# A change to a kernel

A Trainium2 kernel in Tile. Each change is traced through the code before it is run; then its result is given, and at the end why.

## The inputs

From the reference program:

~~~python
D_MODEL = 2048
BATCH = 1
SEQ = 256
DEPTH = 1
HEAD_DIM = 128
ATTN_GROUPS = ((128, 1), (512, 4), (2048, 16))
HEADS_PER_GROUP = 4
N_ATTN_HEADS = HEADS_PER_GROUP * len(ATTN_GROUPS)
ATTN_WIDTH = N_ATTN_HEADS * HEAD_DIM
ATTN_OUT_WIDTH = HEADS_PER_GROUP * HEAD_DIM
ROPE_THETA = 10000.0
POOL_WINDOWS = (2, 4, 8, 16)
POOL_GROUP_DIM = D_MODEL // 8
POOL_WIDTH = len(POOL_WINDOWS) * POOL_GROUP_DIM
N_MEM = 256
MEM_HEADS = 4
MEM_HEAD_DIM = D_MODEL // 8
MEM_WIDTH = MEM_HEADS * MEM_HEAD_DIM
N_BRANCHES = 3
IN_COLS = POOL_WIDTH + 3 * ATTN_WIDTH + MEM_WIDTH + N_BRANCHES * D_MODEL
D_FF = 5632
EPS = 1e-6
NEG = -1e30
kernel_name = "hybrid_gated_pool_dilated_mem_encoder"
_drawn_inputs = setup_inputs
def setup_inputs(seed: int = 0) -> dict:
    key = jax.random.key(seed)
    ks = iter(jax.random.split(key, 32))
    L = DEPTH
    def w(shape, fan_in):
        return jax.random.normal(next(ks), shape, jnp.float32) * fan_in ** -0.5
    def gain(shape):
        return 1.0 + 0.02 * jax.random.normal(next(ks), shape, jnp.float32)
    return {
        "x": jax.random.normal(next(ks), (BATCH, SEQ, D_MODEL), jnp.float32),
        "mem": jax.random.normal(next(ks), (BATCH, N_MEM, D_MODEL), jnp.float32),
        "positions": jnp.broadcast_to(jnp.arange(SEQ, dtype=jnp.int32), (BATCH, SEQ)),
        "ffn1_norm": gain((L, D_MODEL)),
        "ffn1_w_gate": w((L, D_MODEL, D_FF), D_MODEL),
        "ffn1_w_up": w((L, D_MODEL, D_FF), D_MODEL),
        "ffn1_w_down": w((L, D_FF, D_MODEL), D_FF),
        "mix_norm": gain((L, D_MODEL)),
        "w_in": w((L, D_MODEL, IN_COLS), D_MODEL),
        "b_gate": 0.01 * jax.random.normal(next(ks), (L, N_BRANCHES * D_MODEL), jnp.float32),
        "pool_w": w((L, len(POOL_WINDOWS), POOL_GROUP_DIM, POOL_GROUP_DIM), POOL_GROUP_DIM),
        "pool_scale": gain((L, POOL_WIDTH)),
        "mem_norm": gain((L, D_MODEL)),
        "w_mem_kv": w((L, D_MODEL, 2 * MEM_WIDTH), D_MODEL),
        "w_up_pool": w((L, POOL_WIDTH, D_MODEL), POOL_WIDTH),
        "w_up_attn": w((L, ATTN_OUT_WIDTH, D_MODEL), ATTN_OUT_WIDTH),
        "w_up_mem": w((L, MEM_WIDTH, D_MODEL), MEM_WIDTH),
        "w_out": w((L, D_MODEL, D_MODEL), D_MODEL),
        "ffn2_norm": gain((L, D_MODEL)),
        "ffn2_w_gate": w((L, D_MODEL, D_FF), D_MODEL),
        "ffn2_w_up": w((L, D_MODEL, D_FF), D_MODEL),
        "ffn2_w_down": w((L, D_FF, D_MODEL), D_FF),
        "final_norm": gain((D_MODEL,)),
    }
def setup_inputs(seed=0):
    import zlib
    import numpy as np
    out = dict(_drawn_inputs(seed))
    spreads = {}
    factors = {'ffn1_norm': 6.409,
     'mix_norm': 5.801,
     'b_gate': 35.837,
     'pool_scale': 20.088,
     'mem_norm': 35.058,
     'ffn2_norm': 25.261,
     'final_norm': 21.102}
    for name, (base, spread) in spreads.items():
        noise = np.random.default_rng([zlib.crc32(name.encode()), seed]).standard_normal(out[name].shape)
        drawn = base * np.exp(spread * noise) if base else spread * noise
        out[name] = __import__('jax').numpy.asarray(drawn.astype(out[name].dtype))
    for name, factor in factors.items():
        out[name] = (out[name] * factor).astype(out[name].dtype)
    return out
~~~

## The kernel

This version passes the check below. Parts that the changes do not touch are left out, as marked.

~~~python
from contextlib import ExitStack
import numpy as np
import concourse.bass as bass
import concourse.tile as tile
from concourse import mybir
from concourse._compat import with_exitstack
F32 = mybir.dt.float32
F32R = mybir.dt.float32r
BF16 = mybir.dt.bfloat16
I32 = mybir.dt.int32
AF = mybir.ActivationFunctionType
ALU = mybir.AluOpType
AX = mybir.AxisListType
P = 128
S = 256
T = S // P
D = 2048
KB = D // P
DFF = 5632
CW = 512
NCH = D // CW
EPS = 1e-6
NEG = -1e30
HEADS = 4
GROUPS = ((128, 1), (512, 4), (2048, 16))
WINDOWS = (2, 4, 8, 16)
POOLW = 1024
ATTNW = 1536
MEMW = 1024
C_Q = POOLW
C_K = C_Q + ATTNW
C_V = C_K + ATTNW
C_M = C_V + ATTNW
C_G = C_M + MEMW
# ... lines 35 to 42 stand in the diff
        314159265358979323846264338327950288419716939937510582097494459230781640628620899,
        10 ** 80,
    )
    rest = 1 / (2 * pi)
    parts = []
    for bits in (14, 26, 38, 50, 62):
        n = int(rest * 2 ** bits)
        parts.append(float(n) / 2.0 ** bits)
        rest -= Fraction(n, 2 ** bits)
    return parts
@with_exitstack
def tile_encoder_layer(ctx: ExitStack, tc: tile.TileContext, a: dict, out: bass.AP):
    nc = tc.nc
    sb = ctx.enter_context(tc.tile_pool(name="sb", bufs=1))
    ps = ctx.enter_context(tc.tile_pool(name="ps", bufs=1, space=bass.MemoryType.PSUM))
    count = [0]
    def nm(s):
# ... lines 60 to 66 stand in the diff
        return sb.tile(shape, dtype, tag="tmp", bufs=4, name=nm(name))
    def half_tmp(shape, dtype, name):
# ... lines 69 to 78 stand in the diff
            nc.vector.tensor_sub(lo, src, hi.bitcast(F32))
# ... lines 80 to 102 stand in the diff
        later.extend((f, soon) for f in work)
    def pop(ticks):
        due = max([k + 1 for k, (_, soon) in enumerate(later) if soon], default=0)
        n = max(-(-due // ticks), -(-len(later) // SPREAD))
        for _ in range(min(n, len(later))):
            later.pop(0)[0]()
# ... lines 109 to 120 stand in the diff
            order += [[(kb + k, t) for t in range(T)] for k in range(4)]
        if last:
            tail = sum(order[-6:], [])
            order = order[:-6] + [[x for x in tail if x[1] == t] for t in range(T)]
        W = {}
# ... lines 126 to 165 stand in the diff
        def piece(i):
            for j in range(4):
                nc.vector.transpose(to[32 * j : 32 * j + 32, :, :, i], frm[32 * i : 32 * i + 32, :, :, j])
        return [lambda i=i: piece(i) for i in range(4)]
    def transposed(src, gain=None):
        L = lslot()
        pending.add(id(L))
        y = tmp([P, 4, S], "turned")
        def split_piece(half):
            r = slice(2 * half, 2 * half + 2)
            if gain is None:
                split(L[:, 0, r], L[:, 1, r], y[:, r])
            else:
                for j in range(2 * half, 2 * half + 2):
                    split(L[:, 0, j], L[:, 1, j], y[:, j], gain[:, j : j + 1])
            if half:
                pending.discard(id(L))
        queue(*turn_pieces(y, src))
# ... lines 184 to 190 stand in the diff
    def rstd_of(ssq, nt=T, r=None):
        if r is None:
            r = rstd_tile(nt)
        v, q = small([P, nt]), small([P, nt])
        nc.vector.reduce_sum(v, ssq, axis=AX.X)
        nc.vector.tensor_scalar(v, v, 1.0 / D, EPS, op0=ALU.mult, op1=ALU.add)
        nc.scalar.activation(q, v, AF.Sqrt)
        nc.vector.reciprocal(r, q)
        nc.vector.tensor_mul(q, r, r)
        nc.vector.tensor_mul(q, q, v)
        nc.vector.tensor_scalar(q, q, -0.5, 1.5, op0=ALU.mult, op1=ALU.add)
        nc.vector.tensor_mul(r, r, q)
        return r
    def late_rstd(ssq):
        r = rstd_tile()
        queue(lambda: rstd_of(ssq, r=r))
# ... lines 207 to 271 stand in the diff
        freq = tmp([P, H], "freq")
        pos_i = sb.tile([P, T], I32, name="pos_i")
        pos = small([P, T], "pos")
        work = slot([P, 14, T * H], F32, "angle")
        hi_r = slot([P, T * H], F32R, "hi_r")
        whole = slot([P, 10, T * H], F32, "whole")
# ... lines 278 to 284 stand in the diff
            nc.vector.tensor_copy(pos, pos_i)
            for t in range(T):
                nc.vector.tensor_scalar(ang[:, t * H : (t + 1) * H], freq, pos[:, t : t + 1], None, op0=ALU.mult)
            nc.vector.tensor_copy(hi_r, ang)
            nc.vector.tensor_copy(hi, hi_r.bitcast(F32))
            nc.vector.tensor_sub(lo, ang, hi)
            for i, part in enumerate(turn_parts()):
                nc.vector.tensor_scalar(work[:, i], lo, part, None, op0=ALU.mult)
                nc.vector.tensor_scalar(work[:, 5 + i], hi, part, None, op0=ALU.mult)
        def within(m):
            nc.vector.tensor_scalar(whole, prod, m, -m, op0=ALU.add, op1=ALU.add)
            nc.vector.tensor_sub(prod, prod, whole)
        def wrap(x):
            nc.vector.tensor_scalar(whole[:, 0], x, ROUND, -ROUND, op0=ALU.add, op1=ALU.add)
            nc.vector.tensor_sub(x, x, whole[:, 0])
        def total():
            nc.vector.tensor_add(acc, work[:, 4], work[:, 9])
            wrap(acc)
            for i in (3, 8, 2, 7, 1, 6, 0, 5):
                nc.vector.tensor_add(acc, acc, work[:, i])
                wrap(acc)
        def tables():
            quarter = ang
            nc.vector.tensor_scalar_add(quarter, acc, 0.25)
            wrap(quarter)
            scale = float(np.float32(2 * np.pi))
            for t in range(T):
                c, s = quarter[:, t * H : (t + 1) * H], acc[:, t * H : (t + 1) * H]
                nc.scalar.activation(rope[:, t, 0, :H], c, AF.Sin, scale=scale)
                nc.scalar.activation(rope[:, t, 0, H:], c, AF.Sin, scale=scale)
                nc.scalar.activation(rope[:, t, 1, :H], s, AF.Sin, scale=-scale)
                nc.scalar.activation(rope[:, t, 1, H:], s, AF.Sin, scale=scale)
        return [load, angles, lambda: within(ROUND_FAR), lambda: within(ROUND), total, tables]
    mem_lhs_in = []
    mem_rstd = []
    def mem_pieces():
        ssq = ssq_tile()
        def squares(t):
            mt = slot([P, D], F32, "mem")
            nc.sync.dma_start(out=mt, in_=a["mem"][t * P : (t + 1) * P, :])
            for n in range(NCH):
                sumsq(ssq, t, n, mt[:, n * CW : (n + 1) * CW])
            if t == T - 1:
                mem_rstd.append(rstd_of(ssq))
        def operand(n):
            L = lslot()
            for f in chunk_lhs(L, a["memT"], n, g_mem):
# ... lines 332 to 347 stand in the diff
        src = X[:, :, n * CW : (n + 1) * CW]
# ... lines 349 to 355 stand in the diff
    )
    rstd2 = late_rstd(ssq2)
    def scaled_copy(dst, acc, r):
        def copy(t):
            nc.scalar.activation(dst[:, t], acc[t], AF.Copy, scale=r[:, t : t + 1])
        queue(*(lambda t=t: copy(t) for t in range(T)), soon=True)
    def scaled_split(dst, acc, r):
        def part(t):
            split(dst[:, 0, t], dst[:, 1, t], acc[t], r[:, t : t + 1])
        queue(*(lambda t=t: part(t) for t in range(T)), soon=True)
    w_in = a["w_in"]
    mem_lhs = [lslot() for _ in range(2)]
    THREE = ((1, 0), (0, 0), (0, 1))
    def mem_head(qT, kT, v, h):
        state = {}
        def scores():
            b = bank([P, T, S])
# ... lines 373 to 381 left out
            scale = 256 ** -0.5
            nc.vector.reduce_max(mx, b, axis=AX.X)
            nc.vector.tensor_scalar(mx, mx, -scale, None, op0=ALU.mult)
            p = half_tmp([P, T, S], F32, "pm")
            for t in range(T):
                nc.scalar.activation(
                    p[:, t], b[:, t], AF.Exp, bias=mx[:, t : t + 1], scale=scale, accum_out=den[:, t : t + 1]
                )
            nc.vector.reciprocal(den, den)
            for t in range(T):
                nc.vector.tensor_scalar(p[:, t], p[:, t], den[:, t : t + 1], None, op0=ALU.mult)
            state["p"] = p
        def turn(i):
            if i == 0:
                state["y"] = half_tmp([P, 2, S], F32, "pmT")
                state["turn"] = turn_pieces(state["y"], state["p"])
            state["turn"][i]()
        def values(L):
            y = state["y"]
            pT = tmp([P, 2, 2, S], "pTs", F32R)
            split(pT[:, 0], pT[:, 1], y)
            b = bank([P, 2, S])
# ... lines 404 to 412 left out
            split(L[:, 0, j : j + 2], L[:, 1, j : j + 2], b)
        return scores, turn, values
    for n in range(2):
        acc = gemm(mem_lhs_in, a["w_mem_kv"], 0, n * CW)
        s = tmp([P, T, CW], "km")
        scaled_copy(s, acc, mem_rstd[0])
        kT = transposed(s)
        acc = gemm(mem_lhs_in, a["w_mem_kv"], 0, MEMW + n * CW)
        v = slot([P, 2, T, CW], F32R, "vm")
        scaled_split(v, acc, mem_rstd[0])
        acc = gemm(lhs_mix, w_in, 0, C_M + n * CW)
        s = tmp([P, T, CW], "qm")
        scaled_copy(s, acc, rstd2)
        qT = transposed(s)
        pending.add(id(mem_lhs[n]))
        heads = [mem_head(qT, kT, v, h) for h in range(2)]
        turns = [[lambda i=i, turn=turn: turn(i) for i in range(4)] for _, turn, _ in heads]
        values = [lambda values=values, n=n: values(mem_lhs[n]) for _, _, values in heads]
        queue(heads[0][0])
        queue(*turns[0])
        queue(heads[1][0], values[0])
        queue(*turns[1])
        queue(values[1])
        queue(lambda n=n: pending.discard(id(mem_lhs[n])))
    band = slot([P, 4, T, S], F32R, "band")
    band_f = slot([P, 4, T, S], F32, "band_f")
    nc.sync.dma_start(out=band_f, in_=a["band"])
    def convert_band(g):
        nc.scalar.activation(band[:, g : g + 2], band_f[:, g : g + 2], AF.Copy)
    queue(*(lambda g=g: convert_band(g) for g in (0, 2)))
    pool_lhs = [lslot(), lslot()]
    def pooling(n, u):
        inv = tmp([P, 2, S], "inv")
        nc.sync.dma_start(out=inv, in_=a["inv_count"][:, 2 * n : 2 * n + 2, :])
        pw_f = tmp([P, 4, S], "pool_w")
# ... lines 448 to 450 left out
        pw = lslot()
        split(pw[:, 0], pw[:, 1], pw_f)
        pooled = lslot()
        for g in range(2):
            b = bank([P, 2, S])
            for cb in range(2):
                c = (2 * g + cb) * P
                for kb in range(T):
                    for part in (1, 0):
                        nc.tensor.matmul(
                            b[:, cb], u[:, part, kb, c : c + P], band[:, 2 * n + g, kb],
                            start=kb == 0 and part == 1, stop=kb == T - 1 and part == 0,
                        )
            m = tmp([P, 2, S], "mean")
            nc.vector.tensor_mul(m, b, inv[:, g].unsqueeze(1).to_broadcast([P, 2, S]))
            r = slice(2 * g, 2 * g + 2)
            split(pooled[:, 0, r], pooled[:, 1, r], m)
        L = pool_lhs[n]
        for g in range(2):
            b = bank([P, 2, S])
            for db in range(2):
                for cb in range(2):
                    j = 2 * g + cb
                    c = slice(db * P, (db + 1) * P)
# ... lines 475 to 479 left out
            for db in range(2):
                j = 2 * g + db
                s = pool_scale[:, 4 * n + j : 4 * n + j + 1]
                split(L[:, 0, j], L[:, 1, j], b[:, db], s)
    for n in range(2):
        pending.add(id(pool_lhs[n]))
        acc = gemm(lhs_mix, w_in, 0, n * CW)
        u = slot([P, 2, T, CW], F32R, "u")
        scaled_split(u, acc, rstd2)
        queue(lambda n=n, u=u: pooling(n, u))
        queue(lambda n=n: pending.discard(id(pool_lhs[n])))
    merged = [slot([P, T, 2 * CW], F32, "merged") for _ in range(2)]
# ... lines 492 to 498 stand in the diff
        acc = gemm(lhs_mix, w_in, 0, C_G + i * D + n * CW)
        g = tmp([P, T, CW], "gate")
        def gate(t, acc=acc):
            nc.vector.scalar_tensor_tensor(
                g[:, t], acc[t], rstd2[:, t : t + 1], bg, op0=ALU.mult, op1=ALU.add
            )
            nc.scalar.activation(g[:, t], g[:, t], AF.Sigmoid)
        queue(*(lambda t=t: gate(t) for t in range(T)), soon=True)
        if beside is not None:
            queue(beside)
        y = gemm(lhs, w_up, 0, n * CW)
        m = merged_chunk(n)
        def merge(t):
            if first:
                nc.vector.tensor_mul(m[:, t], y[t], g[:, t])
            else:
                nc.vector.tensor_mul(g[:, t], y[t], g[:, t])
                nc.vector.tensor_add(m[:, t], m[:, t], g[:, t])
        queue(*(lambda t=t: merge(t) for t in range(T)), soon=True)
    for n in range(NCH):
        gated(0, n, pool_lhs, a["w_up_pool"], True)
    def scale_rope():
        for t in range(T):
            nc.vector.tensor_scalar(rope[:, t], rope[:, t], rstd2[:, t : t + 1], None, op0=ALU.mult)
# ... lines 523 to 529 stand in the diff
            r = tmp([P, T, CW], "rot")
            s = tmp([P, T, CW], "swap")
            def rotate(t, acc=acc, r=r, s=s):
                src = acc[t].rearrange("p (h d) -> p h d", h=HEADS)
                rt = r[:, t].rearrange("p (h d) -> p h d", h=HEADS)
                st = s[:, t].rearrange("p (h d) -> p h d", h=HEADS)
                cos, sin = rope[:, t, 0], rope[:, t, 1]
                nc.vector.tensor_mul(rt, src, cos.unsqueeze(1).to_broadcast([P, HEADS, P]))
                nc.vector.tensor_mul(
                    st[:, :, :H], src[:, :, H:], sin[:, :H].unsqueeze(1).to_broadcast([P, HEADS, H])
                )
                nc.vector.tensor_mul(
                    st[:, :, H:], src[:, :, :H], sin[:, H:].unsqueeze(1).to_broadcast([P, HEADS, H])
                )
                nc.vector.tensor_add(r[:, t], r[:, t], s[:, t])
            queue(*(lambda t=t, f=rotate: f(t) for t in range(T)), soon=True)
            queue(*turn_pieces(qkT[g][:, sel], r))
        acc = gemm(lhs_mix, w_in, 0, C_V + g * CW)
        scaled_copy(values[g], acc, rstd2)
    attn_lhs = [lslot()]
    def scores(h, state):
        p = tmp([P, T, 2 * S], "p")
        for t in range(T):
            b = bank([P, 2 * S])
            blk = slice(t * P, (t + 1) * P)
            nc.tensor.matmul(b[:, :S], qkT[0][:, 0, h, blk], qkT[0][:, 1, h], start=True, stop=True)
            for g in (1, 2):
                c = S + (g - 1) * P
# ... lines 558 to 560 left out
            nc.vector.tensor_add(p[:, t], b, mask[:, t])
        mx, den = small([P, T]), small([P, T])
        scale = 128 ** -0.5
        nc.vector.reduce_max(mx, p, axis=AX.X)
        nc.vector.tensor_scalar(mx, mx, -scale, None, op0=ALU.mult)
        for t in range(T):
            nc.scalar.activation(
                p[:, t], p[:, t], AF.Exp, bias=mx[:, t : t + 1], scale=scale, accum_out=den[:, t : t + 1]
            )
        nc.vector.reciprocal(den, den)
        for t in range(T):
            nc.vector.tensor_scalar(p[:, t], p[:, t], den[:, t : t + 1], None, op0=ALU.mult)
        state["pT"] = tmp([P, 4, S], "pT")
        state["turn"] = turn_pieces(state["pT"], p)
    def mix_values(h, pT):
        b = bank([P, S])
        cols = slice(h * P, (h + 1) * P)
        for mb in range(T):
            nc.tensor.matmul(b, values[0][:, mb, cols], pT[:, mb], start=mb == 0, stop=False)
        for g in (1, 2):
            for t in range(T):
                blk = slice(t * P, (t + 1) * P)
                nc.tensor.matmul(
                    b[:, blk], values[g][:, t, cols], pT[:, 1 + g, blk], start=False, stop=g == 2 and t == T - 1
                )
        split(attn_lhs[0][:, 0, h], attn_lhs[0][:, 1, h], b)
    for n in range(NCH):
        state = {}
        queue(lambda h=n, state=state: scores(h, state))
        queue(*(lambda i=i, state=state: state["turn"][i]() for i in range(4)))
        gated(2, n, mem_lhs, a["w_up_mem"], False, lambda h=n, state=state: mix_values(h, state["pT"]))
    pending.add(id(attn_lhs[0]))
    queue(lambda: pending.discard(id(attn_lhs[0])))
    merged_lhs = []
# ... lines 595 to 601 stand in the diff
        xs = X[:, :, n * CW : (n + 1) * CW]
        def residual(t, n=n, acc=acc, xs=xs):
# ... lines 604 to 618 stand in the diff
            nc.scalar.activation(one, ssq4[:, 0, :1], AF.Sqrt)
        if n == NCH - 1:
            r = rstd_of(ssq4[:, t : t + 1], 1)
            rows = slice(t * P, (t + 1) * P)
            for c0, c1, c2 in ((0, 640, 1024), (1024, 1664, 2048)):
                nc.vector.tensor_scalar(XG[t][:, c0:c1], XG[t][:, c0:c1], r, None, op0=ALU.mult)
                nc.scalar.activation(XG[t][:, c1:c2], XG[t][:, c1:c2], AF.Copy, scale=r)
                (nc.scalar if c0 else nc.sync).dma_start(out=out[rows, c0:c2], in_=XG[t][:, c0:c2])
    ffn(lhs3, [rstd3], a["ffn2_w_gate"], a["ffn2_w_up"], a["ffn2_w_down"], after2)
    flush()
_MATRICES = [
    "ffn1_w_gate", "ffn1_w_up", "ffn1_w_down", "w_in", "w_mem_kv",
    "w_up_pool", "w_up_attn", "w_up_mem", "w_out", "ffn2_w_gate", "ffn2_w_up", "ffn2_w_down",
]
def _token_order():
    r = np.arange(16).reshape(4, 4).T.reshape(-1)
    return (r[:, None] + 16 * np.arange(S // 16)).reshape(-1)
def _constants():
    i = _token_order()
    blocks = i.reshape(T, P)
    near = np.abs(blocks[:, :, None] - i) <= GROUPS[0][0] // 2
    apart = blocks[:, :, None] - blocks[:, None, :]
    keep = np.concatenate([near] + [apart % dil == 0 for _, dil in GROUPS[1:]], axis=2)
    mask = np.where(keep, 0.0, NEG).astype(np.float32).transpose(1, 0, 2)
    bands, counts = [], []
    for w in WINDOWS:
        lo, hi = np.clip(i - w // 2, 0, S), np.clip(i + w // 2 + 1, 0, S)
        inside = (i[:, None] >= lo) & (i[:, None] < hi)
        bands.append(inside - (hi - lo) * np.eye(S))
        counts.append(hi - lo)
    band = np.stack(bands).astype(np.float32).reshape(4, T, P, S).transpose(2, 0, 1, 3)
    inv = np.float32(1) / np.stack(counts).astype(np.float32)
    freq = np.float32(10000.0) ** (-np.arange(64, dtype=np.float32) / np.float32(64))
    return {
        "mask": mask,
        "band": band,
        "inv_count": np.broadcast_to(inv, (P, 4, S)),
        "freq": np.broadcast_to(freq.astype(np.float32), (P, 64)),
    }
def kernel(**inputs):
    import concourse.bacc as _bacc
    from concourse.bass_utils import run_bass_kernel_spmd as _run
    i = {k: np.asarray(v) for k, v in inputs.items()}
    order = _token_order()
    x = i["x"][0][order]
    def columns(v):
        return v.reshape(-1, P).T
    def blocks(v):
        return v.reshape(S, KB, P).transpose(2, 1, 0)
    def tiles(w):
        k, n = w.shape
        w = w.reshape(k // CW, 4, P, n // CW, CW).transpose(3, 0, 2, 1, 4)
        return w.reshape(n // CW, k // CW, P, 4 * CW)
    arrays = {
        "x": x,
        "xT": blocks(x),
        "mem": i["mem"][0],
        "memT": blocks(i["mem"][0]),
        "positions": i["positions"][0][order].reshape(T, P).T,
# ... lines 678 to 680 left out
        "final_norm": i["final_norm"].reshape(1, D),
    }
    for k in _MATRICES:
        arrays[k] = tiles(i[k][0])
# ... lines 685 to 687 left out
    arrays = {f"in_{k}": np.ascontiguousarray(v) for k, v in arrays.items()}
    nc = _bacc.Bacc("TRN2", target_bir_lowering=False, num_devices=1)
    args = {
        k[3:]: nc.dram_tensor(k, v.shape, mybir.dt.from_np(v.dtype), kind="ExternalInput").ap()
        for k, v in arrays.items()
    }
    out = nc.dram_tensor("out", (S, D), F32, kind="ExternalOutput").ap()
# ... lines 695 to 700 left out
~~~

## The check

Each version is built for the chip and then run in the instruction-level simulator with its race detector on. The run must end, and the outputs must be finite and agree with the reference within bounds. A version can fail by a data race, a semaphore race, a deadlock, NaN or inf, wrong values, a read of memory that it has not written, or a refusal by the build. The simulator fills memory that was never written with NaN and refuses most reads of bytes that still belong to an earlier tile. Tile gives a tile its slot at its first write; tiles of one tag take their slots in the order in which the code first writes them, while other ready work may be reordered; a deadlock over slots is found when the kernel is built.

## Change 1, to the kernel above

~~~diff
--- before.py
+++ after.py
@@ -35,8 +35,11 @@
 ROUND = 1.5 * 2.0 ** 23
 ROUND_FAR = 1.5 * 2.0 ** 33
 WARM = 9
-SPREAD = 16
-QUARTERS = {1: (0,), 2: (1,), 3: (2, 3)}
+SPREAD = 32
+SEVEN = (0, 2, 5)
+OPENING = (1, 0, 3, 2, 4, 5, 6, 7)
+QUARTERS = {3: (0,), 2: (1,), 4: (2,), 5: (3,)}
+PARTS = ((0, 2), (2, 5), (5, 8), (8, 11))
 def turn_parts():
     from fractions import Fraction
     pi = Fraction(
@@ -60,7 +63,7 @@
         count[0] += 1
         return f"{s}{count[0]}"
     def slot(shape, dtype=F32, name="slot"):
-        return sb.tile(shape, dtype, tag="slot", bufs=13, name=nm(name))
+        return sb.tile(shape, dtype, tag="slot", bufs=14, name=nm(name))
     def lslot():
         return slot([P, 2, 4, S], F32R, "lhs")
     def tmp(shape, name="tmp", dtype=F32):
@@ -69,10 +72,15 @@
         return sb.tile(shape, dtype, tag="half", bufs=2, name=nm(name))
     def small(shape, name="sm"):
         return sb.tile(shape, F32, tag="small", bufs=10, name=nm(name))
-    def acc_tile():
-        return ps.tile([P, T, CW], F32, tag="acc", bufs=2, name=nm("acc"))
-    def bank(shape):
-        return ps.tile(shape, F32, tag="bank", bufs=4, name=nm("bank"))
+    def psum(i, shape, name="bank"):
+        return ps.tile(shape, F32, tag=f"p{i}", bufs=1, name=nm(name))
+    turn = {"acc": 0, "bank": 0}
+    def acc_banks(sets=((0, 1), (2, 3))):
+        turn["acc"] += 1
+        return [psum(i, [P, CW], "acc") for i in sets[turn["acc"] % len(sets)]]
+    def bank(shape, among=(4, 5, 6, 7)):
+        turn["bank"] += 1
+        return psum(among[turn["bank"] % len(among)], shape)
     def split(hi, lo, src, scale=None):
         if scale is None:
             nc.scalar.activation(hi, src, AF.Copy)
@@ -80,23 +88,44 @@
         else:
             nc.scalar.activation(hi, src, AF.Copy, scale=scale)
             nc.vector.scalar_tensor_tensor(lo, src, scale, hi.bitcast(F32), op0=ALU.mult, op1=ALU.subtract)
-    def weights(w, row, col, piece=4, beside=()):
+    def operands():
+        return [sb.tile([P, 4, CW], F32R, tag=tag, bufs=2, name=nm(tag)) for tag in ("wh", "wl")]
+    def weights(w, row, col):
         wf = sb.tile([P, 4, CW], F32, tag="wf", bufs=3, name=nm("wf"))
-        block = w[col // CW, row // CW].rearrange("p (k c) -> p k c", k=4)
+        nc.sync.dma_start(out=wf, in_=w[col // CW, row // CW].rearrange("p (k c) -> p k c", k=4))
+        wh, wl = operands()
+        for r in (slice(0, 2), slice(2, 4)):
+            split(wh[:, r], wl[:, r], wf[:, r])
+        return wh, wl
+    def pair_weights(w, cols, j, seven, piece=2, beside=()):
+        wf = sb.tile([P, 4, CW], F32, tag="wf", bufs=3, name=nm("wf"))
         beside = list(beside)
-        halves = [
-            [sb.tile([P, 2, CW], F32R, tag=tag, bufs=4, name=nm(tag)) for tag in ("wh", "wl")] for _ in range(2)
-        ]
-        for k in range(0, 4, piece):
-            if beside:
-                beside.pop(0)()
-            nc.sync.dma_start(out=wf[:, k : k + piece], in_=block[:, k : k + piece])
-            step = min(piece, 2)
-            for j in range(k, k + piece, step):
-                wh, wl = halves[j // 2]
-                r = slice(j % 2, j % 2 + step)
-                split(wh[:, r], wl[:, r], wf[:, j : j + step])
-        return halves
+        wh, wl = operands()
+        raw = 3 if seven else 4
+        for n in range(2):
+            block = w[n][cols[n] // CW, j // 2].rearrange("p (k c) -> p k c", k=4)
+            for k in range(0, 2, piece):
+                if beside:
+                    beside.pop(0)()
+                r = slice(2 * n + k, 2 * n + k + piece)
+                nc.sync.dma_start(out=wf[:, r], in_=block[:, 2 * (j % 2) + k : 2 * (j % 2) + k + piece])
+                if piece < 2:
+                    split(wh[:, r], wl[:, r], wf[:, r])
+        if not seven:
+            if piece == 2:
+                for r in (slice(0, 2), slice(2, 4)):
+                    split(wh[:, r], wl[:, r], wf[:, r])
+            return wh, wl
+        sums = slot([P, 4, CW], F32, "sums")
+        nc.vector.tensor_add(sums[:, 0:2], wf[:, 1:3], wf[:, 3:4].to_broadcast([P, 2, CW]))
+        nc.vector.tensor_add(sums[:, 2], sums[:, 0], wf[:, 2])
+        nc.vector.tensor_add(sums[:, 3], sums[:, 2], wf[:, 0])
+        th, tl = slot([P, 4, CW], F32R, "sumsh"), slot([P, 4, CW], F32R, "sumsl")
+        for r in (slice(0, 2), slice(2, 4)):
+            nc.scalar.activation(th[:, r], sums[:, r], AF.Copy)
+        nc.vector.tensor_sub(tl, sums, th.bitcast(F32))
+        split(wh[:, :3], wl[:, :3], wf[:, :3])
+        return wh, wl, th, tl
     later = []
     pending = set()
     def queue(*work, soon=False):
@@ -109,12 +138,8 @@
     def flush():
         while later:
             later.pop(0)[0]()
-    def gemm(lhs, w, row, col, before=None, piece=None, last=False):
-        if last:
-            parts = [bank([P, CW]) for _ in range(T)]
-        else:
-            acc = acc_tile()
-            parts = [acc[:, t] for t in range(T)]
+    def gemm(lhs, w, row, col, last=False, sets=((0, 1), (2, 3))):
+        parts = acc_banks(sets)
         n = 4 * len(lhs)
         order = []
         for kb in range(0, n, 4):
@@ -126,40 +151,187 @@
         for pairs in order:
             for kb, t in pairs:
                 if kb // 4 not in W:
-                    beside = before(kb // 4) if before is not None else ()
-                    W[kb // 4] = weights(w, row + kb * P, col, piece(kb // 4) if piece else 4, beside or ())
+                    W[kb // 4] = weights(w, row + kb * P, col)
                 L = lhs[kb // 4]
                 if t == 0 and kb % 4 == 0 and id(L) in pending:
                     flush()
-                if t == 0 and kb % 2 == 0 and kb:
-                    pop((n - kb) // 2)
-                wh, wl = W[kb // 4][kb // 2 % 2]
-                hi = L[:, 0, kb % 4, t * P : (t + 1) * P]
-                lo = L[:, 1, kb % 4, t * P : (t + 1) * P]
-                nc.tensor.matmul(parts[t], lo, wh[:, kb % 2], start=kb == 0, stop=False)
-                nc.tensor.matmul(parts[t], hi, wh[:, kb % 2], start=False, stop=False)
-                nc.tensor.matmul(parts[t], hi, wl[:, kb % 2], start=False, stop=kb == n - 1)
+                if t == 0 and kb:
+                    pop(n - kb)
+                wh, wl = W[kb // 4]
+                k = kb % 4
+                hi = L[:, 0, k, t * P : (t + 1) * P]
+                lo = L[:, 1, k, t * P : (t + 1) * P]
+                nc.tensor.matmul(parts[t], lo, wh[:, k], start=kb == 0, stop=False)
+                nc.tensor.matmul(parts[t], hi, wh[:, k], start=False, stop=False)
+                nc.tensor.matmul(parts[t], hi, wl[:, k], start=False, stop=kb == n - 1)
         return parts
+    SEVEN_PRODUCTS = {
+        "q1": (2, 0, 1), "q6": (6, 1, 2), "q7": (5, 1, 1), "q5": (4, 1, 0), "q2": (0, 0, 0), "q4": (1, 1, 3), "q3": (7, 0, 2),
+    }
+    EIGHT_PRODUCTS = {"q2": (0, 0), "q4": (1, 0), "q3": (0, 1), "q8": (1, 1)}
+    BANK = {"q1": 0, "q6": 1, "q7": 2, "q5": 3, "q2": 4, "q4": 5, "q3": 6, "q8": 7}
+    def pair_gemm(lhs, w, cols, order, out, after_seven=(), before=None, pieces=None):
+        pop(1)
+        Q = {}
+        def product(q, lhsh, lhsl, wh, wl, first, final):
+            if q not in Q:
+                Q[q] = psum(BANK[q], [P, CW], q)
+            nc.tensor.matmul(Q[q], lhsl, wh, start=first, stop=False)
+            nc.tensor.matmul(Q[q], lhsh, wh, start=False, stop=False)
+            nc.tensor.matmul(Q[q], lhsh, wl, start=False, stop=final)
+        def steps(j, W, uses, total):
+            kind, L = lhs[j]
+            if kind:
+                for q, (i, sums, b) in SEVEN_PRODUCTS.items():
+                    uses[q] += 1
+                    yield q, (L[:, 0, i], L[:, 1, i], W[2 * sums][:, b], W[2 * sums + 1][:, b]), uses[q] == 1, uses[q] == total[q]
+            else:
+                tile, half = L
+                for q, (t, n) in EIGHT_PRODUCTS.items():
+                    for k in range(2):
+                        uses[q] += 1
+                        tok = slice(t * P, (t + 1) * P)
+                        b = 2 * n + k
+                        yield q, (
+                            tile[:, 0, 2 * half + k, tok], tile[:, 1, 2 * half + k, tok], W[0][:, b], W[1][:, b]
+                        ), uses[q] == 1, uses[q] == total[q]
+        sevens = [j for j in order if lhs[j][0]]
+        total = {q: 0 for q in BANK}
+        for j in order:
+            if lhs[j][0]:
+                for q in SEVEN_PRODUCTS:
+                    total[q] += 1
+            else:
+                for q in EIGHT_PRODUCTS:
+                    total[q] += 2
+        uses = {q: 0 for q in BANK}
+        left = sum(7 if lhs[j][0] else 8 for j in order)
+        for j in order:
+            if id(lhs[j]) in pending:
+                flush()
+            beside = before(j) if before is not None else ()
+            W = pair_weights(w, cols, j, lhs[j][0], pieces(j) if pieces else 2, beside or ())
+            for i, (q, ops, first, final) in enumerate(steps(j, W, uses, total)):
+                product(q, *ops, first, final)
+                left -= 1
+                if final:
+                    finish(q, Q, out)
+                if left:
+                    pop(left)
+            if j == sevens[-1]:
+                queue(*after_seven, soon=True)
+    def finish(q, Q, out):
+        (c11, c21), (c12, c22) = [[out[n][:, t] for t in range(T)] for n in range(2)]
+        if q == "q1":
+            nc.scalar.activation(c11, Q["q1"], AF.Copy)
+        elif q == "q6":
+            Q["v"] = half_tmp([P, CW], F32, "v")
+            nc.vector.tensor_sub(Q["v"], Q["q6"], c11)
+        elif q == "q7":
+            nc.vector.tensor_sub(c21, Q["q7"], Q["v"])
+        elif q == "q5":
+            nc.vector.tensor_add(c12, Q["q5"], Q["v"])
+            nc.vector.tensor_sub(c22, Q["q5"], c21)
+        else:
+            c = {"q2": c11, "q4": c21, "q3": c12, "q8": c22}[q]
+            nc.vector.tensor_add(c, Q[q], c)
     one = sb.tile([P, 1], F32, name="one")
     nc.vector.memset(one, 1.0)
     nc.scalar.activation(one, one, AF.Copy)
     idle_in = slot([P, CW], BF16, "idle")
     nc.vector.memset(idle_in, 0.0)
-    idle_out = bank([P, CW])
+    idle_out = psum(7, [P, CW], "idle")
     for _ in range(WARM):
         nc.tensor.matmul(idle_out, idle_in[:, :P], idle_in, start=True, stop=True)
     gains = sb.tile([P, 4 * KB + 8], F32, name="gains")
     nc.sync.dma_start(out=gains, in_=a["gains"])
     g_ffn1, g_mix, g_mem, g_ffn2 = (gains[:, i * KB : (i + 1) * KB] for i in range(4))
     pool_scale = gains[:, 4 * KB :]
+    ident = sb.tile([P, P], F32, name="ident")
+    nc.gpsimd.memset(ident, 1.0)
+    nc.gpsimd.affine_select(
+        out=ident, in_=ident, pattern=[[-1, P]], base=0, channel_multiplier=1, compare_op=ALU.is_equal, fill=0.0
+    )
     X = sb.tile([P, T, D], F32, name="X")
-    def chunk_lhs(L, src, n, gain, piece=4):
+    def chunk_lhs(L, src, n, gain):
         xt = tmp([P, 4, S], "xt")
-        def part(j):
-            nc.sync.dma_start(out=xt[:, j : j + piece], in_=src[:, 4 * n + j : 4 * n + j + piece, :])
-            for k in range(j, j + piece):
+        def part():
+            nc.sync.dma_start(out=xt, in_=src[:, 4 * n : 4 * n + 4, :])
+            for k in range(4):
                 split(L[:, 0, k], L[:, 1, k], xt[:, k], gain[:, 4 * n + k : 4 * n + k + 1])
-        return [lambda j=j: part(j) for j in range(0, 4, piece)]
+        return [part]
+    def pair_tiles():
+        kept, tiles = [], []
+        for j in range(KB // 2):
+            if j in SEVEN:
+                tiles.append((True, slot([P, 2, 8, P], F32R, "seven")))
+            else:
+                if len(kept) % 2 == 0:
+                    shared = lslot()
+                kept.append(j)
+                tiles.append((False, (shared, (len(kept) - 1) % 2)))
+        return tiles
+    def fill_pair(place, src, gain):
+        seven, L = place
+        if not seven:
+            tile, half = L
+            def part(k):
+                j = 2 * half + k
+                split(tile[:, 0, j], tile[:, 1, j], src()[:, k], gain[:, k : k + 1])
+            return [lambda k=k: part(k) for k in range(2)]
+        F = tmp([P, 8, P], "blocks")
+        def own(k):
+            nc.scalar.activation(
+                F[:, 2 * k : 2 * k + 2], src()[:, k].rearrange("p (t c) -> p t c", t=T), AF.Copy, scale=gain[:, k : k + 1]
+            )
+        def sums():
+            nc.vector.tensor_sub(F[:, 4], F[:, 3], F[:, 1])
+            nc.vector.tensor_sub(F[:, 5], F[:, 2], F[:, 3])
+            nc.vector.tensor_sub(F[:, 6], F[:, 2], F[:, 4])
+            nc.vector.tensor_sub(F[:, 7], F[:, 0], F[:, 6])
+        def parts():
+            split(L[:, 0], L[:, 1], F)
+        return [lambda: own(0), lambda: own(1), sums, parts]
+    def turn_steps(src, half, among, then):
+        state = {}
+        def one(k, t):
+            if not state:
+                state["b"] = bank([P, 2, S], among)
+            c = (2 * half + k) * P
+            nc.tensor.transpose(state["b"][:, k, t * P : (t + 1) * P], src[:, t, c : c + P], ident)
+        return [lambda k=k, t=t: one(k, t) for k in range(2) for t in range(T)] + then(lambda: state["b"])
+    def turned_lhs(src, among, gain=None):
+        L = lslot()
+        pending.add(id(L))
+        def then(half):
+            def part(b, k=slice(0, 2)):
+                r = slice(2 * half + k.start, 2 * half + k.stop)
+                split(L[:, 0, r], L[:, 1, r], b()[:, k], None if gain is None else gain[:, r])
+                if half and k.stop == 2:
+                    pending.discard(id(L))
+            if gain is None:
+                return lambda b: [lambda: part(b)]
+            return lambda b: [lambda k=k: part(b, slice(k, k + 1)) for k in range(2)]
+        return L, [f for half in range(2) for f in turn_steps(src, half, among, then(half))]
+    def turned_pairs(places, n, src, among, gain):
+        pieces = []
+        for half in range(2):
+            place = places[2 * n + half]
+            pending.add(id(place))
+            g = gain[:, 2 * half : 2 * half + 2]
+            pieces += turn_steps(src, half, among, lambda b, place=place, g=g: fill_pair(place, b, g))
+            pieces.append(lambda place=place: pending.discard(id(place)))
+        return pieces
+    def squared_pairs(places, n, src, gain):
+        y = tmp([P, 4, S], "turned")
+        pieces = turn_pieces(y, src)
+        for half in range(2):
+            place = places[2 * n + half]
+            pending.add(id(place))
+            r = slice(2 * half, 2 * half + 2)
+            pieces += fill_pair(place, lambda r=r: y[:, r], gain[:, r])
+            pieces.append(lambda place=place: pending.discard(id(place)))
+        return pieces
     def turn_pieces(dst, src):
         to = dst.rearrange("p k (t i c) -> p t k i c", t=T, c=32)
         frm = src.rearrange("p t (k j c) -> p t k j c", j=4, c=32)
@@ -184,7 +356,7 @@
         queue(*(lambda half=half: split_piece(half) for half in range(2)))
         return L
     def sumsq(ssq, t, n, src):
-        junk = sb.tile([P, CW], BF16, tag="junk", bufs=1, name=nm("junk"))
+        junk = half_tmp([P, CW], BF16, "junk")
         nc.scalar.activation(junk, src, AF.Square, accum_out=ssq[:, t, n : n + 1])
     def rstd_tile(nt=T):
         return sb.tile([P, nt], F32, tag="rstd", bufs=4, name=nm("rstd"))
@@ -207,65 +379,64 @@
         return r
     def ssq_tile():
         return sb.tile([P, T, NCH], F32, tag="ssq", bufs=2, name=nm("ssq"))
-    lhs1 = [lslot() for _ in range(NCH)]
+    lhs1 = pair_tiles()
     ssq1 = ssq_tile()
     rstd1 = []
-    def load_x(n):
-        return chunk_lhs(lhs1[n], a["xT"], n, g_ffn1, 1 if n == 0 else 2)
-    def load_rows(k, then):
-        quarters = QUARTERS.get(k, ())
-        for q in quarters:
+    def load_x(j):
+        xt = half_tmp([P, 2, S], F32, "xt")
+        step = 1 if j == OPENING[0] else 2
+        fill = fill_pair(lhs1[j], lambda: xt, g_ffn1[:, 2 * j : 2 * j + 2])
+        def part(k):
+            nc.sync.dma_start(out=xt[:, k : k + step], in_=a["xT"][:, 2 * j + k : 2 * j + k + step, :])
+            for f in fill[k : k + step] if step == 1 else fill:
+                f()
+        def rows(q):
             t, half = q // 2, slice((q % 2) * D // 2, (q % 2 + 1) * D // 2)
             nc.sync.dma_start(out=X[:, t, half], in_=a["x"][t * P : (t + 1) * P, half])
-            def squares(q=q, t=t):
+            def squares():
                 for n in (2 * (q % 2), 2 * (q % 2) + 1):
                     sumsq(ssq1, t, n, X[:, t, n * CW : (n + 1) * CW])
             queue(squares)
-        if QUARTERS[3][-1] in quarters:
-            queue(lambda: rstd1.append(rstd_of(ssq1)))
-            queue(*then, soon=True)
+        pieces = [lambda k=k: part(k) for k in range(0, 2, step)]
+        return pieces + [lambda q=q: rows(q) for q in QUARTERS.get(j, ())]
     def ffn(lhs, rstd, w_gate, w_up, w_down, after_chunk, operand=None, first=None, side=()):
-        side = list(side)
-        done = 0
-        for part, chunks in enumerate(((0, 6), (6, 11))):
+        for part, chunks in enumerate(PARTS):
             hT = []
+            turns = []
             for c in range(*chunks):
                 opening = c == 0 and first is not None
-                kw = dict(before=first, piece=lambda k: 1 if k == 0 else 2) if opening else {}
-                gate = gemm(lhs, w_gate, 0, c * CW, **kw)
-                s = tmp([P, T, CW], "silu")
-                def silu(t, s=s, gate=gate):
-                    nc.scalar.activation(s[:, t], gate[t], AF.Silu, scale=rstd[0][:, t : t + 1])
-                after = [lambda t=t, f=silu: f(t) for t in range(T)]
-                if not opening:
-                    queue(*after, soon=True)
-                if side:
-                    queue(side.pop(0))
-                up = gemm(lhs, w_up, 0, c * CW, before=(lambda k: load_rows(k, after)) if opening else None)
-                def product(t, s=s, up=up):
+                kw = dict(before=first, pieces=lambda j: 1 if j == OPENING[0] else 2) if opening else {}
+                g, u = tmp([P, T, CW], "gate"), tmp([P, T, CW], "up")
+                order = OPENING if opening else range(KB // 2)
+                pair_gemm(lhs, (w_gate, w_up), (c * CW, c * CW), order, (g, u), turns, **kw)
+                if opening:
+                    queue(lambda: rstd.append(rstd_of(ssq1)), soon=True)
+                def silu(t, g=g):
+                    nc.scalar.activation(g[:, t], g[:, t], AF.Silu, scale=rstd[0][:, t : t + 1])
+                def product(t, g=g, u=u):
                     nc.vector.scalar_tensor_tensor(
-                        s[:, t], up[t], rstd[0][:, t : t + 1], s[:, t], op0=ALU.mult, op1=ALU.mult
+                        u[:, t], u[:, t], rstd[0][:, t : t + 1], g[:, t], op0=ALU.mult, op1=ALU.mult
                     )
-                queue(*(lambda t=t, f=product: f(t) for t in range(T)), soon=True)
-                hT.append(transposed(s))
-                if side:
-                    queue(side.pop(0))
+                queue(*(lambda t=t, f=f: f(t) for t in range(T) for f in (silu, product)), soon=True)
+                L, turns = turned_lhs(u, (0, 1) if c + 1 < chunks[1] else (4, 5))
+                hT.append(L)
+            queue(*turns)
+            pieces = list(side[part]) if side else []
             for n in range(NCH):
-                last = part == 1 and n == NCH - 1 and first is None
-                acc = gemm(hT, w_down, done * CW, n * CW, last=last)
-                def residual(t, n=n, acc=acc, part=part):
+                final = part == len(PARTS) - 1
+                for _ in range(-(-len(pieces) // (NCH - n))):
+                    queue(pieces.pop(0), soon=True)
+                acc = gemm(
+                    hT, w_down, chunks[0] * CW, n * CW, last=final and n == NCH - 1 and first is None, sets=((0, 1), (2, 3))
+                )
+                def residual(t, n=n, acc=acc, final=final):
                     xs = X[:, t, n * CW : (n + 1) * CW]
                     nc.vector.scalar_tensor_tensor(xs, acc[t], 0.5, xs, op0=ALU.mult, op1=ALU.add)
-                    if part == 1:
+                    if final:
                         after_chunk(n, t)
                 queue(*(lambda t=t, f=residual: f(t) for t in range(T)), soon=True)
-                if part == 1 and operand is not None:
+                if final and operand is not None:
                     operand(n)
-                if side:
-                    queue(side.pop(0))
-            done = chunks[1]
-        assert not side
-    mask = sb.tile([P, T, 2 * S], F32, name="mask")
     rope = sb.tile([P, T, 2, P], F32, name="rope")
     H = 64
     def rope_pieces():
@@ -278,7 +449,6 @@
         ang, hi, lo, acc = work[:, 10], work[:, 11], work[:, 12], work[:, 13]
         prod = work[:, :10]
         def load():
-            nc.sync.dma_start(out=mask, in_=a["mask"])
             nc.sync.dma_start(out=freq, in_=a["freq"])
             nc.sync.dma_start(out=pos_i, in_=a["positions"])
         def angles():
@@ -332,16 +502,9 @@
                 f()
             mem_lhs_in.append(L)
         return [lambda t=t: squares(t) for t in range(T)], [lambda n=n: operand(n) for n in range(NCH)]
-    def idle():
-        pass
     def side_work():
         mem_ssq, mem_ops = mem_pieces()
-        pieces = rope_pieces()
-        pieces = [idle] + pieces + [idle] + mem_ssq
-        pieces += [idle] * (12 + NCH - len(pieces)) + [idle, idle]
-        for f in mem_ops:
-            pieces += [f, idle]
-        return pieces
+        return [rope_pieces(), mem_ssq, [], mem_ops]
     lhs_mix = []
     ssq2 = ssq_tile()
     def after1(n, t):
@@ -349,7 +512,9 @@
         sumsq(ssq2, t, n, src[:, t])
     def operand1(n):
         src = X[:, :, n * CW : (n + 1) * CW]
-        lhs_mix.append(transposed(src, g_mix[:, 4 * n : 4 * n + 4]))
+        L, pieces = turned_lhs(src, (4, 5, 6, 7), g_mix[:, 4 * n : 4 * n + 4])
+        lhs_mix.append(L)
+        queue(*pieces, soon=True)
     ffn(
         lhs1, rstd1, a["ffn1_w_gate"], a["ffn1_w_up"], a["ffn1_w_down"], after1,
         operand1, first=load_x, side=side_work(),
@@ -492,7 +657,7 @@
     def merged_chunk(n):
         return merged[n // 2][:, :, (n % 2) * CW : (n % 2 + 1) * CW]
     def gated(i, n, lhs, w_up, first, beside=None):
-        bg = sb.tile([P, CW], F32, tag="bg", bufs=2, name=nm("bg"))
+        bg = half_tmp([P, CW], F32, "bg")
         nc.sync.dma_start(
             out=bg, in_=a["b_gate"][:, i * D + n * CW : i * D + (n + 1) * CW].partition_broadcast(P)
         )
@@ -523,7 +688,10 @@
     queue(scale_rope)
     qkT = [slot([P, 2, HEADS, S], F32, "qkT") for _ in GROUPS]
     v01 = slot([P, 2, T, CW], F32, "v01")
-    values = [v01[:, 0], v01[:, 1], slot([P, T, CW], F32, "v2")]
+    v2 = slot([P, 2, T, CW], F32, "v2")
+    values = [v01[:, 0], v01[:, 1], v2[:, 0]]
+    mask = v2[:, 1]
+    nc.sync.dma_start(out=mask, in_=a["mask"])
     for g in range(3):
         for sel, c0 in enumerate((C_Q, C_K)):
             acc = gemm(lhs_mix, w_in, 0, c0 + g * CW)
@@ -595,7 +763,7 @@
     for n in range(NCH):
         gated(1, n, attn_lhs, a["w_up_attn"], False)
         merged_lhs.append(transposed(merged_chunk(n)))
-    lhs3 = []
+    lhs3 = pair_tiles()
     ssq3 = ssq_tile()
     for n in range(NCH):
         acc = gemm(merged_lhs, a["w_out"], 0, n * CW)
@@ -604,15 +772,22 @@
             nc.vector.tensor_add(xs[:, t], acc[t], xs[:, t])
             sumsq(ssq3, t, n, xs[:, t])
         queue(*(lambda t=t, f=residual: f(t) for t in range(T)), soon=True)
-        lhs3.append(transposed(xs, g_ffn2[:, 4 * n : 4 * n + 4]))
+        gain = g_ffn2[:, 4 * n : 4 * n + 4]
+        if n < NCH - 1:
+            queue(*turned_pairs(lhs3, n, xs, (4, 5, 6, 7), gain), soon=True)
+        else:
+            queue(*squared_pairs(lhs3, n, xs, gain))
     rstd3 = late_rstd(ssq3)
     ssq4 = ssq_tile()
-    gf = slot([P, D], F32, "gf")
-    XG = [slot([P, D], F32, "xg") for _ in range(T)]
+    gains4 = []
+    XG = []
     def after2(n, t):
         c = slice(n * CW, (n + 1) * CW)
         if n == 0 and t == 0:
-            nc.sync.dma_start(out=gf, in_=a["final_norm"].partition_broadcast(P))
+            gains4.append(slot([P, D], F32, "gf"))
+            XG.extend(slot([P, D], F32, "xg") for _ in range(T))
+            nc.sync.dma_start(out=gains4[0], in_=a["final_norm"].partition_broadcast(P))
+        gf = gains4[0]
         sumsq(ssq4, t, n, X[:, t, c])
         nc.vector.tensor_mul(XG[t][:, c], X[:, t, c], gf[:, c])
         if n == 2 and t == T - 1:
~~~

### Trace

1. Hunks in order.
   - SPREAD, SEVEN, OPENING, QUARTERS and PARTS change.
   - "slot" goes from 13 to 14 bufs.
   - PSUM becomes tags p0..p7, bufs=1.
   - wh/wl become two whole [P,4,CW] tiles; `pair_weights` adds sums/sumsh/sumsl slots.
   - `gemm` takes p0-p3 in pairs; `pair_gemm` and `finish` are a seven-product scheme on all eight banks.
   - `ident` and PE transposes arrive.
   - `pair_tiles`, `fill_pair` and the turned/squared helpers are new; junk and bg move to "half".
   - `load_x`, `ffn` and the side work are rebuilt.
   - mask moves into `v2[:, 1]`; `lhs3` uses pairs; gf/XG are created late.

2. SBUF bytes per partition, small tiles padded to 32 B.
   - slot 14·8192 = 114688; tmp 16384; half 4096; wf 24576; wh+wl 2·2·8192 = 32768; X 16384; rope 2048. Sum 210944.
   - gains 288, ident 512, small 320, rstd 128, ssq 64, one and pos_i 64. Total 212320.
   - The Trainium skill gives about 208 KiB usable, 212992 B. The old layout (13 slots, mask 4096, junk 1024, bg 4096, no ident) sums to 212832, so the new one is smaller. Each new half tile (xt, v, bg) is at most 2048 B.

3. Is the algebra right? With A(t,k) and B(k,n), F0..F3 = A11, A21, A12, A22. F4 = A22-A21, F5 = A12-A22, F6 = A12-A22+A21, F7 = A11-F6. wf holds B11, B21, B12, B22; the sums are B21+B22, B12+B22, S = B21+B22+B12, and S+B11.
   - c11 = q1+q2 = A12B21+A11B11.
   - c21 = q7-q6+q1+q4: q4-q6 leaves A21B11-(A12-A22)S; adding q7 and q1 gives A21B11+A22B21.
   - c12 = q5+q6-q1+q3 = A11B12+A12B22.
   - c22 = q5-(q7-v) = A21B12+A22B22.
   The last needs c21 before q4 is added. q4 becomes final only at j=7, q5 at j=5, so the order holds.

4. Do the eight-product pairs share the banks correctly? q2, q4, q3, q8 map to (t,n) = (0,0), (1,0), (0,1), (1,1), matching c11, c21, c12, c22. `b = 2 * n + k` matches wf's layout. `start` comes only from `uses[q] == 1`, each product has its own bank, and nothing clears another group's written bits. `wh[:, 3]` stays unwritten on a seven, but b there is only 0, 1 or 2 when sums is 0.

5. Can a queued transpose ask for a bank held by a product? Turns use (0, 1) and are queued after `j == sevens[-1]`, j=5, when q1 and q6 have been evacuated. Sixteen products remain; `pop(left)` with left=1 drains every soon item. The next call opens with `pop(1)`, draining silu and product before q1 takes p0. A part's last chunk uses (4, 5) during the down gemm, which holds p0-p3. Hence no cycle.

6. Opening trip. j=1: four iterations of piece 1, two beside pieces; both halves of xt are loaded and filled before the products. j=0: one part, all four fills. j=3: part plus rows(0), two pops. QUARTERS covers q 0..3 at j=3, 2, 4, 5. Squares enter `later` before `rstd.append`, and silu follows it, so `rstd[0]` exists.

7. Slots in code order.
   - ffn1: lhs1 6 (three sevens, shared tiles for 1/3, 4/6 and 7), hT 3, sums 3 = 12. Rope's 3 meet only 6+2 in part 0 and are drained there.
   - Final down: hT 3, mem_lhs_in 4, lhs_mix 4 = 11.
   - Mem: at most 4+4+2+3 = 13.
   - Attention: lhs_mix 4, mem_lhs 2, merged 2, qkT 3, v01, v2, attn_lhs = 14.
   - The old 13 disagrees with that 14. There, only the split into attn_lhs could stall; the later scores calls do not depend on it and likely freed qkT by reordering. With 14 that stall is unnecessary.
   - ffn2: 6+3+3 = 12; gf and XG come after lhs3 is last read.

8. Tags "tmp" (4) and "half" (2). At j=5 tmp holds the previous u plus g and u; the opening adds blocks, within four. In ffn2's opening squared_pairs holds one y. For half, v lives from q6 to q5 inside one j, with one slot left for a junk. pm and pmT take both, but those heads drain before the first bg, because `scaled_split(u, ...)` is soon and stands behind them.

9. Is lhs3 ready when read? Pieces for pairs 0-5 are soon and drain in the next w_out gemm. Pairs 6 and 7 are pending, and `if id(lhs[j]) in pending: flush()` runs them before use, with rstd3 behind them. The same tuple object is added, discarded and tested.

10. PE transposes: fp32 src, fp32 ident, fp32 PSUM; four go into one [P,2,S] bank. Each may clear the bank's bits, but the Trainium skill's PSUM page says only bits are cleared, not data, and nothing accumulates there. `affine_select` keeps ones where p - c equals 0. Every finish and split reads one PSUM tensor per VectorE instruction; GpSimd touches SBUF only.

11. Mask: `v2[:, 1]` is [P,T,512], the width of `p[:, t]`; values use `v2[:, 0]`. The DMA precedes every scores call in code, and Tile orders the read after it. Names such as `turn`, `one` and `tile` are rebound only in inner scopes.

12. Forecast: no fault emerges. The riskiest new access is the transpose into p0/p1 between two pair gemms, closed by `queue(*after_seven, soon=True)` with `pop(left)`. Remaining doubt lies in the tight SBUF total and in the rounding of the seven-product sums, which still carry hi and lo parts. A pass is expected.

Verdict before the run: it passes the check (chance of passing: 84 in 100).

### Result

The version passed the check. It also gave the right result on a Trainium2 chip.

## Why change 1 passed

A near version deadlocked:

~~~text
DeadlockException: Deadlock detected!
Tile bank1495_11470 (needed by I-11471, InstMatmult from kernel.py::300) is waiting for a slot of tag 'p5' of pool 'ps' (bufs=1); all of that tag's slots are held by q41488_11425.
Tile bank1503_11517 (needed by I-11518, InstMatmult from kernel.py::300) is waiting for a slot of tag 'p6' of pool 'ps' (bufs=1); all of that tag's slots are held by q31489_11430.
Tile wh1529_11728 (needed by I-11741, InstActivation from kernel.py::86) is waiting for a slot of tag 'wh' of pool 'sb' (bufs=2); all of that tag's slots are held by wh1520_11655, wh1523_11688.
[cut]
~~~

From that version to this one (the hunks that bear on the fault; 3 others are left out):

~~~diff
--- before.py
+++ after.py
@@ -172,4 +172,5 @@
     BANK = {"q1": 0, "q6": 1, "q7": 2, "q5": 3, "q2": 4, "q4": 5, "q3": 6, "q8": 7}
     def pair_gemm(lhs, w, cols, order, out, after_seven=(), before=None, pieces=None):
+        pop(1)
         Q = {}
         def product(q, lhsh, lhsl, wh, wl, first, final):
@@ -322,4 +323,14 @@
             pieces.append(lambda place=place: pending.discard(id(place)))
         return pieces
+    def squared_pairs(places, n, src, gain):
+        y = tmp([P, 4, S], "turned")
+        pieces = turn_pieces(y, src)
+        for half in range(2):
+            place = places[2 * n + half]
+            pending.add(id(place))
+            r = slice(2 * half, 2 * half + 2)
+            pieces += fill_pair(place, lambda r=r: y[:, r], gain[:, r])
+            pieces.append(lambda place=place: pending.discard(id(place)))
+        return pieces
     def turn_pieces(dst, src):
         to = dst.rearrange("p k (t i c) -> p t k i c", t=T, c=32)
@@ -762,5 +773,9 @@
             sumsq(ssq3, t, n, xs[:, t])
         queue(*(lambda t=t, f=residual: f(t) for t in range(T)), soon=True)
-        queue(*turned_pairs(lhs3, n, xs, (4, 5, 6, 7), g_ffn2[:, 4 * n : 4 * n + 4]))
+        gain = g_ffn2[:, 4 * n : 4 * n + 4]
+        if n < NCH - 1:
+            queue(*turned_pairs(lhs3, n, xs, (4, 5, 6, 7), gain), soon=True)
+        else:
+            queue(*squared_pairs(lhs3, n, xs, gain))
     rstd3 = late_rstd(ssq3)
     ssq4 = ssq_tile()
~~~

The tightest place is the start of ffn2. `pair_gemm` holds all eight one-slot PSUM tags, and q2, q4, q3 and q8 on p4 to p7 are released only after their last product at j=7. Nothing that j=6 or j=7 needs may therefore ask for one of those banks.

The passing code makes the first three w_out chunks' `turned_pairs` pieces `soon=True`, so the next `gemm` drains them. The last chunk has no next `gemm`, so it uses `squared_pairs`, whose `turn_pieces` transposes on VectorE from SBUF to SBUF. Its pieces run inside the open products, at least one at each `pop(left)`, and ask for no PSUM slot; they are gone during j=1, so the `flush()` guard at j=6 finds nothing pending. `pop(1)` also clears the last `soon` residuals before the first product.

The near version queued every chunk's PE transposes on (4, 5, 6, 7) without `soon`. Its message shows two `bank` tiles waiting for p5 and p6, held by q4 and q3 tiles. The numbers in the tile names, counted in code order, fit this call: bank1495 and bank1503 are the turns for pairs 6 and 7. The transposes need the banks, the operands need the transposes, and q4 and q3 need those operands before they finish. The `wh` wait would be backlog behind it. The deciding rule, that a waiting tile needs its one-slot tag released, is in the message; the cycle follows from the code.

The trace in hindsight. Step 9 is wrong on one point: `flush()` does not run the pieces for pairs 6 and 7. `pop(left)` takes at least one piece after each product, so those eleven pieces, rstd3 included, are gone during j=1, while the products are open. Step 9 also did not say why running them there is harmless, namely that `squared_pairs` takes no PSUM bank; step 5 tested only the hT turns on (0, 1) and (4, 5), and step 12 named that access as riskiest. The algebra of step 3, the 212320 and 212832 bytes of step 2 and the 14 attention slots recount correctly. Step 7's account of how the old 13 slots sufficed is a guess about reordering. The pass settles the doubts over SBUF space and rounding for this input, and the chip run gave the right result too.

To carry over. When a gemm comes to hold every one-slot PSUM tag until its last product, check each deferred piece that can run inside it: one that supplies a later operand must not need any of those tags.
